# A change to a kernel

A Trainium2 kernel in raw Bass. Each change is traced through the code before it is run; then its result is given, and at the end why.

## The inputs

From the reference program:

~~~python
D_MODEL = 1024
BATCH = 1
SEQ = 1024
DEPTH = 1
DEC_BATCH = 8
DEC_SEQ = 4
PAST_LEN = 4096
PAGE_SIZE = 128
MIX_ATTN = D_MODEL // 2
N_HEADS = 8
HEAD_DIM = MIX_ATTN // N_HEADS
N_KV_HEADS = 2
GROUP = N_HEADS // N_KV_HEADS
CONV_CH = D_MODEL - MIX_ATTN
CONV_W = 31
CMP_BLOCK = 32
CMP_STRIDE = 16
CMP_HID = 2 * HEAD_DIM
SLC_BLOCK = 64
TOP_K = 16
WINDOW = 512
Q_BLOCK = 128
D_FF = 4 * D_MODEL
PLE_DIM = 256
Q_COLS = N_HEADS * HEAD_DIM
KV_COLS = 2 * N_KV_HEADS * HEAD_DIM
GATE_COLS = 3 * N_HEADS
CONV_COLS = 2 * CONV_CH
N_IN = Q_COLS + 3 * KV_COLS + GATE_COLS + CONV_COLS
EPS = 1e-6
NEG = -1e30
FORCE_BONUS = 1e4
kernel_name = "nsa_conformer_parallel_heads_step"
F32 = jnp.float32
~~~

The reference program's inputs, by name, type and shape:

~~~text
x_prompt: float32 [1, 1024, 1024]
x_sample: float32 [8, 4, 1024]
p_prompt: float32 [1, 1, 1024, 256]
p_sample: float32 [1, 8, 4, 256]
cache_cmp_kv: float32 [1, 320, 128, 2, 2, 64]
cache_slc_kv: float32 [1, 320, 128, 2, 2, 64]
cache_win_kv: float32 [1, 8, 512, 2, 2, 64]
state_conv: float32 [1, 8, 30, 512]
page_table: int32 [8, 32]
g_attn: float32 [1, 1024]
w_in: float32 [1, 1024, 2328]
w_cmp1: float32 [1, 2, 32, 64, 128]
w_cmp2: float32 [1, 2, 128, 64]
pe_cmp: float32 [1, 2, 32, 64]
conv_w: float32 [1, 31, 512]
conv_b: float32 [1, 512]
ln_conv_g: float32 [1, 512]
ln_conv_b: float32 [1, 512]
w_out: float32 [1, 1024, 1024]
g_mlp: float32 [1, 1024]
w_up: float32 [1, 1024, 4096]
w_down: float32 [1, 4096, 1024]
g_ple: float32 [1, 1024]
w_ple: float32 [1, 256, 1024]
w_ple_gate: float32 [1, 1024, 1024]
g_final: float32 [1024]
~~~

## The kernel

This version passes the check below. Parts that the changes do not touch are left out, as marked.

~~~python
from contextlib import ExitStack
import concourse.bass as bass
from concourse import mybir
ALU = mybir.AluOpType
ACT = mybir.ActivationFunctionType
AX_X = mybir.AxisListType.X
F32 = mybir.dt.float32
F32R = mybir.dt.float32r
I32 = mybir.dt.int32
ds = bass.ds
P = 128
D = 1024
KT = D // P
T = 1024
QB = T // P
# ... lines 16 to 23 left out
H, KVH, G, DH = 8, 2, 4, 64
# ... lines 25 to 53 left out
    def sem(self, name):
        s = self.nc.alloc_semaphore(name=name)
        self.sems.append(s)
        return s
# ... lines 58 to 71 left out
def build_program(nc, a):
    with ExitStack() as ctx:
# ... lines 74 to 96 left out
        c.gate_p = keep("gate_p", [P, QB, 3 * H])
        c.gate_s = keep("gate_s", [P, 2, 3])
        c.QB = keep("QB", [P, B, 32])
# ... lines 100 to 159 left out
PROJ_OFF = AREA
# ... lines 161 to 165 left out
REST_OFF = WRAW_OFF + 4096
# ... lines 167 to 172 left out
NR = QB + 1
X_BATCHES = ((0, 1, 2), (3, 4, 5), (6, 7, 8))
X_KEPT_ORDER = (0, 6, 7, 8, 2, 3, 4, 5, 1)
AUX = ([f"xn{r}" for r in range(NR)] + [f"xT{r}" for r in X_KEPT_ORDER[1:]] + ["state", "conv"] + [f"rows{r}" for r in range(NR)] + ["gate"])
# ... lines 177 to 185 left out
def aux(name):
    return AUX.index(name)
# ... lines 188 to 195 left out
def n_rows(r):
    return P if r < QB else SR
def sent(r):
    return (3 if r >= QB // 2 else 2) if r < QB else 2 + B
def sent_from(slot, upto):
    return 16 * sum(sent(r) for r in range(slot, upto + 1, 2))
def front(c):
# ... lines 203 to 205 left out
    c.V = c.at("V", [P, QB, 2, P], F32, B1_OFF)
# ... lines 207 to 212 left out
    xn = [c.at(f"xn{s}", [P, D], F32, B1_OFF + 4096 * s) for s in range(2)]
    junk = c.at("x_squares", [P, D], F32, B1_OFF + 8192)
    g_rows = c.at("g_rows", [P, D], F32, B1_OFF + 12288)
# ... lines 216 to 219 left out
    x_rows = [c.at(f"x_rows{r}", [P, D], F32, PROJ_OFF + 4096 * r) for r in range(NR)]
# ... lines 221 to 234 left out
    ss = c.at("x_sums", [P, NR], F32, REST_OFF + 1152)
    x_rstd = c.at("x_rstd", [P, NR], F32, REST_OFF + 1216)
# ... lines 237 to 261 left out
    g_loaded, g_spread, g_kept, x_loaded = c.sem("g_loaded"), c.sem("g_spread"), c.sem("g_rows_kept"), [c.sem(f"x_rows_loaded{r}") for r in range(NR)]
    squared, x_var, x_root, x_inv, scaled = c.sem("x_squared"), c.sem("x_var"), c.sem("x_root"), c.sem("x_inverse"), c.sem("x_scaled")
    x0_turned, x0_kept = c.sem("x_first_turned"), c.sem("x_first_kept")
    turned = [c.sem("bank_a_written"), c.sem("bank_b_written")]
# ... lines 266 to 276 left out
    raw_loaded = [[c.sem(f"raw_loaded_{queue}{s}") for s in range(4)] for queue in ("sp", "pool")]
# ... lines 278 to 287 left out
    with (nc.psum_tensor("ps_p0", [P, NCH, 512], F32) as ps0, nc.psum_tensor("ps_p1", [P, NCH, 512], F32) as ps1,
# ... lines 289 to 295 left out
        def both_read(eng, name):
            for half in range(2):
                eng.wait_ge(read[half], aux(name) + 1)
        def load_quad(eng, engine_type, part, g):
            s = g % 4
            if g == 0:
                eng.wait_ge(rows_sent[0], sent_from(0, QB - 2))
                eng.wait_ge(rows_sent[1], sent_from(1, QB - 1))
            elif g == 1:
                eng.wait_ge(turned[1], aux("rows8") + 1)
            elif g == 2:
                eng.wait_ge(conv_step, conv_taps)
                eng.wait_ge(s_new, CT)
                eng.wait_ge(turned[1], aux("conv") + 1)
# ... lines 310 to 322 left out
        def _(sp):
            def rows(r):
                src = a["x_prompt"][0, P * r:P * r + P, :] if r < QB else a["x_sample"].rearrange("b t f -> (b t) f")
                sp.dma_start(x_rows[r][0:n_rows(r), :], src).then_inc(x_loaded[r], 16)
# ... lines 327 to 334 left out
            def store_rows(r):
                both_read(sp, f"rows{r}")
                for e, (name_p, name_s) in enumerate(kv_out):
                    src = rowbuf[r % 2][:, KVC * e:KVC * e + KVC]
                    if r < QB:
# ... lines 340 to 348 left out
            for r in X_BATCHES[0]:
                rows(r)
            weights(0)
            for r in X_BATCHES[1]:
                rows(r)
            weights(1)
            for r in X_BATCHES[2]:
                rows(r)
# ... lines 357 to 402 left out
        def _(pool):
            nc.gpsimd.memset(c.ident[:], 0.0).then_inc(made, 1)
            nc.gpsimd.memset(c.ones[:], 1.0).then_inc(made, 1)
            nc.gpsimd.memset(c.eps[:], EPS).then_inc(made, 1)
            nc.gpsimd.memset(ss[:], 1.0).then_inc(made, 1)
            pool.wait_ge(made, 4)
            nc.gpsimd.affine_select(out=c.ident[:], in_=c.ident[:], compare_op=ALU.not_equal, fill=1.0,
                                    base=0, pattern=[[-1, P]], channel_multiplier=1).then_inc(made, 1)
            nc.gpsimd.iota(t_i[:, 0:H], pattern=[[-1, H]], base=126, channel_multiplier=0).then_inc(made, 1)
            nc.gpsimd.iota(t_i[:, 8:9], pattern=[[0, 1]], base=0, channel_multiplier=1).then_inc(made, 1)
            pool.wait_ge(made, 7)
            nc.gpsimd.iota(t_i[0:DH, 12:16], pattern=[[1, PAIRS]], base=127 + 1 - 3, channel_multiplier=0).then_inc(made, 1)
            pool.wait_ge(made, 8)
            nc.gpsimd.iota(t_i[DH:P, 12:16], pattern=[[1, PAIRS]], base=127 + 5 - 3, channel_multiplier=0).then_inc(made, 1)
            pool.wait_ge(made, 9)
            nc.gpsimd.memset(u[:, :, 0:HIST], 0.0).then_inc(u_zero, 1)
            nc.gpsimd.memset(c.QB[:], 0.0).then_inc(zeroed, 1)
            for n, name in enumerate(("g_attn", "g_mlp", "g_ple")):
                pool.dma_start(t_rows[n * KT:(n + 1) * KT, :], a[name].rearrange("o (k p) -> (o k) p", p=P)).then_inc(loaded, 16)
            pool.dma_start(t_rows[3 * KT:4 * KT, :], a["g_final"].rearrange("(k p) -> k p", p=P)).then_inc(loaded, 16)
            for n, name in enumerate(("conv_b", "ln_conv_g", "ln_conv_b")):
                pool.dma_start(t_rows[32 + n * CT:32 + (n + 1) * CT, :], a[name].rearrange("o (k p) -> (o k) p", p=P)).then_inc(loaded, 16)
            pool.dma_start(t_conv[:, :], a["conv_w"].rearrange("o w f -> (o w) f")).then_inc(loaded, 16)
            pool.dma_start(pe_rows[:, :], a["pe_cmp"].rearrange("o c (j e) d -> (o c j) (e d)", e=2)).then_inc(loaded, 16)
            pool.dma_start(c.pages[0:1, :], a["page_table"].rearrange("(o b) n -> o (b n)", o=1)).then_inc(pages_loaded, 16)
            for s in range(2):
                pool.dma_start(st_rows[s][0:4 * HIST, :], a["state_conv"][0, 4 * s:4 * s + 4].rearrange("b t f -> (b t) f")).then_inc(state_loaded, 16)
            for cc in range(2):
                pool.dma_start(w2[:, cc, :], a["w_cmp2"][0, cc]).then_inc(w2_loaded, 16)
            def send_x(r):
                m, n = X_KEPT_ORDER.index(r), n_rows(r)
                if m < 1:
                    pool.wait_ge(x0_kept, 2)
                else:
                    both_read(pool, f"xT{r}")
                for half in range(2):
                    slot = 2 * (m % 2) + half
                    pool.dma_start(x_spill[:, 4 * half:4 * half + 4, P * r:P * r + n], x_out[slot][:, :, 0:n]).then_inc(x_sent[slot], 16)
            send_x(0)
            pool.wait_ge(scaled, NR)
            nc.gpsimd.memset(c.Vn[:], 0.0).then_inc(zeroed, 1)
            nc.gpsimd.memset(c.VcP[:], 0.0).then_inc(zeroed, 1)
            pool.wait_ge(zeroed, 3)
            shape = [P, CT, B, NEW]
            y_s = c.y[:, :, T:R].rearrange("p k (b t) -> p k b t", t=NEW)
            def new_u(r):
                u_ready(pool, r)
                nc.gpsimd.tensor_copy(us[:, r, :, HIST:HIST + NEW], u[:, r, HIST + T:HIST + R].rearrange("p (b t) -> p b t", t=NEW)).then_inc(s_new, 1)
            def tap(k):
                if k == 0:
                    pool.wait_ge(s_new, CT)
                    both_read(pool, "state")
                    pool.wait_ge(masked, 10)
                else:
                    pool.wait_ge(s_added, k)
                w = c.conv_w[:, :, k:k + 1].rearrange("p k (o t) -> p k o t", o=1).to_broadcast(shape)
                nc.gpsimd.tensor_tensor(s_prod[k % 2][:], us[:, :, :, k:k + NEW], w, ALU.mult).then_inc(s_made, 1)
                pool.wait_ge(s_made, k + 1)
                other = y_s if k else c.conv_v[:, 0, :].rearrange("p (k o t) -> p k o t", o=1, t=1).to_broadcast(shape)
                nc.gpsimd.tensor_tensor(y_s, s_prod[k % 2][:], other, ALU.add).then_inc(s_added, 1)
            for r in X_KEPT_ORDER[1:]:
                send_x(r)
            for r in range(CT):
                new_u(r)
            for k in range(CW):
                tap(k)
            pool.wait_ge(pages_loaded, 16)
            for g in (2, 3):
                load_quad(pool, mybir.EngineType.Pool, 1, g)
            pool.wait_ge(W.done, NT)
            for s in range(2):
                nc.gpsimd.memset(Xhi[s][:, :, 128:NC + 2].bitcast(F32), 0.0).then_inc(padded, 1)
                nc.gpsimd.memset(Xlo[s][:, :, 128:NC + 2].bitcast(F32), 0.0).then_inc(padded, 1)
# ... lines 476 to 478 left out
        def _(act):
            act.dma_start(g_row[:], a["g_attn"]).then_inc(g_loaded, 16)
            def square(r):
                n = n_rows(r)
# ... lines 483 to 485 left out
                nc.scalar.activation(junk[0:n, :], x_rows[r][0:n, :], ACT.Square, accum_out=ss[0:n, r:r + 1]).then_inc(squared, 1)
            def root(r):
                n = n_rows(r)
                act.wait_ge(x_var, r + 1)
                nc.scalar.activation(x_rstd[0:n, r:r + 1], x_rstd[0:n, r:r + 1], ACT.Sqrt).then_inc(x_root, 1)
            def high(r):
                n = n_rows(r)
                for half in range(2):
                    act.wait_ge(turned[half], aux(f"xn{r}") + 1)
                    nc.scalar.activation(Ahi[:, 4 * half:4 * half + 4, P * r:P * r + n], small[half][:, 0:4 * n].rearrange("p (k n) -> p k n", n=n),
                                         ACT.Copy).then_inc(x_hi, 1)
            def keep_x(r):
                n, m = n_rows(r), X_KEPT_ORDER.index(r)
                for half in range(2):
# ... lines 500 to 502 left out
                    else:
                        act.wait_ge(turned[half], aux(f"xT{r}") + 1)
# ... lines 505 to 510 left out
            def keep_state():
                for s in range(2):
                    act.wait_ge(turned[s], aux("state") + 1)
                    nc.scalar.activation(us[:, :, 4 * s:4 * s + 4, 0:HIST], small[s][:, 0:480].rearrange("p (k b t) -> p k b t", k=CT, b=4),
                                         ACT.Copy).then_inc(read[s], 1)
            def keep_conv():
                for e in range(2):
                    act.wait_ge(turned[e], aux("conv") + 1)
                    nc.scalar.activation(crow[:, e, :], small[e][0:SR, :], ACT.Copy).then_inc(read[e], 1)
            def keep_rows(r):
                n = n_rows(r)
                if r >= 2:
                    act.wait_ge(rows_sent[r % 2], sent_from(r % 2, r - 2))
                if r == QB:
                    act.wait_ge(zeroed, 3)
                for half, (o, w) in enumerate(((0, 512), (512, 256))):
                    act.wait_ge(turned[half], aux(f"rows{r}") + 1)
                    values = c.V[:, r, half, :] if r < QB else c.Vn[0:SR, half, :]
                    nc.scalar.activation(rowbuf[r % 2][0:n, o:o + w], small[half][0:n, 0:w], ACT.Copy)
                    nc.scalar.activation(values, small[half][0:n, w - P:w], ACT.Copy).then_inc(read[half], 1)
            def epilogue(t):
# ... lines 532 to 538 left out
                elif kind == "q":
                    nc.scalar.activation(three(c.proj[:, n, :]), src, ACT.Copy, scale=c.qscale[:, n:n + 1]).then_inc(free[t % 2], 1)
# ... lines 541 to 543 left out
            def silu(n, k):
                if n in SILU_UNITS and k % 2 == 1:
                    act.wait_ge(ln_scaled, NCH)
                    t = 2 * SILU_UNITS.index(n) + k // 2
                    nc.scalar.activation(c.y[:, t, :], c.y[:, t, :], ACT.Silu, bias=c.conv_v[:, 2, t:t + 1],
                                         scale=c.conv_v[:, 1, t:t + 1]).then_inc(ln_done, 1)
# ... lines 550 to 590 left out
            for t in range(2, NT):
# ... lines 592 to 617 left out
                if t == 18:
# ... lines 619 to 621 left out
                    for e in range(KVH):
                        for g in range(G):
                            h = G * e + g
                            i = nc.scalar.activation(c.QB[DH * e:DH * e + DH, :, NEW * h:NEW * h + NEW],
# ... lines 626 to 667 left out
        def _(pe):
# ... lines 669 to 681 left out
            def begin(half, name):
                pe.wait_ge(read[half], aux(name))
            def side(name):
                kind, r = name.rstrip("0123456789"), name[len(name.rstrip("0123456789")):]
                r = int(r) if r else None
                if kind in ("xn", "xT"):
                    n = n_rows(r)
                    if kind == "xn":
                        pe.wait_ge(scaled, r + 1)
                    src = xn[r % 2] if kind == "xn" else x_rows[r]
                    for half in range(2):
                        if aux(name):
# ... lines 694 to 696 left out
                        mm.then_inc(turned[half], 1)
                elif kind == "state":
                    pe.wait_ge(state_loaded, 32)
                    for s in range(2):
# ... lines 701 to 703 left out
                        mm.then_inc(turned[s], 1)
                elif kind == "conv":
                    u_ready(pe, CT - 1)
                    for e, at in enumerate((HIST + T - SR, HIST + T)):
# ... lines 708 to 710 left out
                        mm.then_inc(turned[e], 1)
                else:
                    n = n_rows(r)
                    pe.wait_ge(free[1], 7)
                    pe.wait_ge(free[0], 7)
                    for half, tiles in enumerate(((KC, VC, KS, VS), (KW, VW))):
# ... lines 717 to 719 left out
                        mm.then_inc(turned[half], 1)
            def first_rows():
                pe.wait_ge(x_loaded[0], 16)
                for half in range(2):
                    for k in range(4):
                        mm = nc.tensor.transpose(ps0[:, 1 + half, P * k:P * k + P], x_rows[0][:, P * (4 * half + k):P * (4 * half + k) + P], c.ident[:])
# ... lines 726 to 751 left out
            pe.wait_ge(g_kept, 2)
# ... lines 753 to 757 left out
            for j in range(NCH):
                if j == NCH - 1:
                    pe.wait_ge(masked, 11)
                both_read(pe, f"xn{3 * j + 2}")
# ... lines 762 to 843 left out
            def norm(n):
# ... lines 845 to 850 left out
                elif 1 <= j <= NCH and step == 0:
                    pe.wait_ge(ln_added, 2 * j)
                    if j == 1:
                        pe.wait_ge(read[1], aux("rows8") + 1)
# ... lines 855 to 857 left out
            for n in range(NU):
# ... lines 859 to 865 left out
                if n == 1:
                    pe.wait_ge(free[0], 10)
                    begin(0, "gate")
                    for r in range(QB):
                        mm = nc.tensor.transpose(ps_a[:, 24 * r:24 * r + 24], gT[0:24, P * r:P * r + P], c.ident[0:24, 0:24])
                    mm.then_inc(turned[0], 1)
                if n >= 2:
                    layer2(n - 2)
            layer1(NU - 1, 0)
            layer1(NU - 1, 1)
            layer2(NU - 2)
            layer2(NU - 1)
        @block.vector
        def _(dve):
            V_ = nc.vector
            dve.wait_ge(made, 9)
            V_.tensor_scalar(c.slope[:].bitcast(I32), t_i[:, 0:H], 23, None, ALU.logical_shift_left).then_inc(masked, 1)
            V_.tensor_scalar(c.qscale[:].bitcast(I32), t_i[:, 12:16], 23, None, ALU.logical_shift_left).then_inc(masked, 1)
            V_.tensor_scalar(t_j[:, 0:1], t_i[:, 8:9], 2, 7, ALU.logical_shift_right, ALU.bitwise_and).then_inc(masked, 1)
            dve.wait_ge(masked, 3)
            V_.tensor_scalar(t_j[:, 1:2], t_j[:, 0:1], -1.0, 126.0, ALU.mult, ALU.add).then_inc(masked, 1)
            dve.wait_ge(masked, 4)
            V_.tensor_scalar(c.row_slope[:].bitcast(I32), t_j[:, 1:2], 23, None, ALU.logical_shift_left).then_inc(masked, 1)
            dve.wait_ge(masked, 5)
            V_.tensor_scalar(c.neg_slope[:], c.slope[:], -1.0, None, ALU.mult).then_inc(masked, 1)
            V_.tensor_scalar(c.neg_row_slope[:], c.row_slope[:], -1.0, None, ALU.mult).then_inc(masked, 1)
            def constants():
                dve.wait_ge(const_turned, 1)
                V_.tensor_copy(c.gains[:].rearrange("p a k -> p (a k)"), ps1[:, 2, 0:32]).then_inc(masked, 1)
                V_.tensor_copy(c.conv_v[:].rearrange("p a k -> p (a k)"), ps1[:, 2, 32:44]).then_inc(masked, 1)
                V_.tensor_copy(c.conv_w[:], ps1[:, 2, 64:64 + CT * 32].rearrange("p (k w) -> p k w", w=32)[:, :, 0:CW]).then_inc(masked, 1)
                V_.tensor_copy(peT[:], ps1[:, 2, 192:224]).then_inc(masked, 1)
            def variance(r):
                x = x_rstd[0:n_rows(r), r:r + 1]
                dve.wait_ge(squared, r + 1)
                V_.tensor_scalar(x, ss[0:n_rows(r), r:r + 1], 1.0 / D, EPS, ALU.mult, ALU.add).then_inc(x_var, 1)
                dve.wait_ge(x_root, r + 1)
                V_.reciprocal(x, x).then_inc(x_inv, 1)
                dve.wait_ge(x_inv, r + 1)
            def scale(r):
                n = n_rows(r)
                if r >= 2:
                    dve.wait_ge(turned[1], aux(f"xn{r - 2}") + 1)
                if r == 0:
                    dve.wait_ge(g_kept, 2)
                V_.scalar_tensor_tensor(out=xn[r % 2][0:n, :], in0=x_rows[r][0:n, :], scalar=x_rstd[0:n, r:r + 1], in1=g_rows[0:n, :],
                                        op0=ALU.mult, op1=ALU.mult).then_inc(scaled, 1)
            def low(r):
                n = n_rows(r)
                for half in range(2):
                    dve.wait_ge(x_hi, 2 * r + half + 1)
                    x = (slice(0, P), slice(4 * half, 4 * half + 4), slice(P * r, P * r + n))
                    V_.tensor_tensor(Alo[x], small[half][:, 0:4 * n].rearrange("p (k n) -> p k n", n=n), Ahi[x].bitcast(F32),
                                     ALU.subtract).then_inc(read[half], 1)
            done = [0] * CT
            steps = [0]
            last = [None] * CT
            def tap():
                ks = [k for k in range(CT) if ready[0] > k and done[k] < CW]
                if not ks:
                    return
                k = min(ks, key=lambda k: (-1 if last[k] is None else last[k], k))
                n = done[k]
                y, x, w = c.y[:, k, 0:T], u[:, k, n:n + T], c.conv_w[:, k, n:n + 1]
                if n == 0:
                    if k == 0:
                        dve.wait_ge(u_zero, 1)
                    u_ready(dve, k)
                    dve.wait_ge(masked, 10)
                    i = V_.tensor_scalar(y, x, w, c.conv_v[:, 0, k:k + 1], ALU.mult, ALU.add)
                else:
                    dve.wait_ge(conv_step, last[k] + 1)
                    i = V_.scalar_tensor_tensor(out=y, in0=x, scalar=w, in1=y, op0=ALU.mult, op1=ALU.add)
                i.then_inc(conv_step, 1)
                last[k] = steps[0]
                steps[0] += 1
                done[k] += 1
            ready = [0]
            def gated(t):
                n = TILES[t][1]
                dve.wait_ge(free[(t - 1) % 2], (t - 1) // 2 + 1)
                dve.wait_ge(W.done, t + 1)
                x = three(u[:, n, HIST:HIST + R])
                V_.tensor_tensor(x, ps[t % 2][:, :, 0:CH], x, ALU.mult).then_inc(free[t % 2], 1)
                ready[0] = n + 1
            def weights_low(t):
                dve.wait_ge(W.hi_ready, t + 1)
                V_.tensor_tensor(W.lo[t % 2][:], W.raw[0][:], W.hi[t % 2][:].bitcast(F32), ALU.subtract).then_inc(W.lo_ready, 1)
            for half in range(2):
                dve.wait_ge(g_spread, half + 1)
                V_.tensor_copy(g_rows[:, 512 * half:512 * half + 512], small[half][:]).then_inc(g_kept, 1)
            def normed(r):
                variance(r)
                scale(r)
            for r in range(3):
                normed(r)
            low(0)
            weights_low(0)
            low(1)
            normed(3)
            low(2)
            normed(4)
            weights_low(1)
            low(3)
            normed(5)
            for r in range(4, 7):
                low(r)
                normed(r + 2)
                if r == 5:
                    constants()
            low(7)
            low(8)
            for t in range(1, NT):
                if t > 1:
                    tap()
                if t + 1 < NT:
                    weights_low(t + 1)
                for m in range(0 if t == 1 else 6 if TILES[t][0] == "a" else 7):
                    tap()
                if TILES[t][0] == "a":
                    gated(t)
                if t == 12:
                    dve.wait_ge(w1_hi, 1)
                    V_.tensor_tensor(w1lo[0][:], w1raw[0][:], w1hi[0][:].bitcast(F32), ALU.subtract).then_inc(w1_lo, 1)
            while steps[0] < conv_taps:
                tap()
            def lo(n, k):
                v = turns_before(n) + k
# ... lines 994 to 1026 left out
            def norm(n):
                j, step = divmod(n - FIRST_NORM, 3)
                if 0 <= j < NCH:
# ... lines 1030 to 1034 left out
                    if step == 0:
                        if j:
                            dve.wait_ge(ln_var, j)
                        else:
                            dve.wait_ge(s_added, CW)
                            dve.wait_ge(conv_step, conv_taps)
                            dve.wait_ge(rows_sent[0], sent_from(0, QB))
                            dve.wait_ge(rows_sent[1], sent_from(1, QB))
                        added(c.y[:, :, part], 2 * j + 1)
                    elif step == 1:
                        dve.wait_ge(ln_summed, j + 1)
                        V_.scalar_tensor_tensor(out=c.y[:, :, part], in0=ps_a[:, 0:CH].rearrange("p (o n) -> p o n", o=1).to_broadcast([P, CT, CH]),
                                                scalar=-1.0 / C, in1=c.y[:, :, part], op0=ALU.mult, op1=ALU.add).then_inc(ln_centred, 1)
# ... lines 1048 to 1050 left out
                if 1 <= j <= NCH and step == 0:
                    dve.wait_ge(ln_var, j)
                    V_.tensor_scalar(rs[:, CH * j - CH:CH * j], ps_b[:, 0:CH], 1.0 / C, EPS, ALU.mult, ALU.add).then_inc(ln_stat, 1)
            def norm_scale(n, k):
# ... lines 1055 to 1061 left out
                else:
                    dve.wait_ge(ln_stat, NCH + 2 + j)
                    V_.tensor_tensor(c.y[:, :, part], c.y[:, :, part], rs[:, part].rearrange("p (o n) -> p o n", o=1).to_broadcast([P, CT, CH]),
                                     ALU.mult).then_inc(ln_scaled, 1)
# ... lines 1066 to 1082 left out
            for n in range(NU):
# ... lines 1084 to 1095 left out
                if n == 2:
                    dve.wait_ge(turned[0], aux("gate") + 1)
                    dve.wait_ge(g_moved, 48)
                    V_.tensor_copy(c.gate_p[:].rearrange("p q g -> p (q g)"), ps_a[:, 0:24 * QB]).then_inc(gate_kept, 1)
# ... lines 1100 to 1104 left out
class NextNorm:
    def __init__(self, c, name, gain, x_ready, sq, before=0):
        self.c, self.gain, self.sq = c, gain, sq
        self.x_ready, self.before = x_ready, before
# ... lines 1109 to 1112 left out
    def act(self, act, j, s):
# ... lines 1114 to 1117 left out
        nc.scalar.activation(c.Ahi2[:, ds(j, 1), :].rearrange("p o r -> p (o r)"), x, ACT.Copy,
                             scale=c.gains[:, self.gain, ds(j, 1)]).then_inc(self.hi, 1)
        nc.scalar.activation(self.sq[s][:], x, ACT.Square).then_inc(self.sq_ready, 1)
    def dve(self, dve, j, s):
        c, nc = self.c, self.c.nc
        after(dve, self.hi, j + 1)
        nc.vector.scalar_tensor_tensor(out=c.Alo2[:, ds(j, 1), :].rearrange("p o r -> p (o r)"), in0=c.xT[:, ds(j, 1), :].rearrange("p o r -> p (o r)"),
                                       scalar=c.gains[:, self.gain, ds(j, 1)],
                                       in1=c.Ahi2[:, ds(j, 1), :].rearrange("p o r -> p (o r)").bitcast(F32), op0=ALU.mult, op1=ALU.subtract).then_inc(self.lo, 1)
# ... lines 1127 to 1134 left out
class InverseRms:
# ... lines 1136 to 1148 left out
    def dve(self, dve, ps):
        for j in range(NCH):
            dve.wait_ge(self.summed, j + 1)
            self.c.nc.vector.tensor_scalar(self.out[:, CH * j:CH * j + CH], ps[:, self.banks[j], 0:CH], 1.0 / D, EPS, ALU.mult, ALU.add).then_inc(self.stat, 1)
# ... lines 1153 to 1186 left out
GRP, ROWS = 4, 32
# ... lines 1188 to 1200 left out
def attend(c, ps):
    nc, a = c.nc, c.a
    S = [c.at(f"S{i}", [P, KVH, width_of(i)], F32, S_OFF + 2 * S_PLACE[i]) for i in range(QB)]
# ... lines 1204 to 1255 left out
    UNITS = [(g, i) for g in range(G) for i in range(QB)]
# ... lines 1257 to 1334 left out
    exp_done, sums_kept, inv_ready, scaled = c.sem("exp_done"), c.sem("sums_kept"), c.sem("inv_ready"), c.sem("scaled")
# ... lines 1336 to 1361 left out
    def on_pool(pool):
# ... lines 1363 to 1402 left out
        for n, (g, i) in enumerate(UNITS):
            pool.wait_ge(inv_ready, n + 1)
            for br, e in SCALE_ORDER:
# ... lines 1406 to 1408 left out
                nc.gpsimd.tensor_scalar(x, x, inv[:, n % 3, 3 * e + br:3 * e + br + 1], c.gate_p[:, i, H * br + h:H * br + h + 1],
                                        ALU.mult, ALU.mult).then_inc(scaled, 1)
# ... lines 1411 to 1413 left out
    def on_pe(pe):
# ... lines 1415 to 1427 left out
        def qk(n, ch):
# ... lines 1429 to 1431 left out
            for br, k0, w in CHUNKS[n][ch]:
                for e in range(KVH):
                    rows = slice(DH * e, DH * e + DH)
                    w0 = P * max(0, i - 4)
                    keys = c.KcP[rows, :] if br == 0 else c.proj[rows, KS, k0:k0 + w] if br == 1 else c.proj[rows, KW, w0 + k0:w0 + k0 + w]
                    mm = nc.tensor.matmul(ps_S[:, s + e, off:off + w], c.q[rows, g, P * i:P * i + P], keys, start=True, stop=True)
                off += w
            mm.then_inc(qk_done, 1)
        def turn(k):
            n, b0 = groups[k]
            blocks = BLOCKS[n][b0:b0 + 2]
            pe.wait_ge(scaled, 6 * n + max({1: 2, 2: 4, 0: 6}[br] for br, _, _ in blocks))
# ... lines 1444 to 1448 left out
        def pv(k):
# ... lines 1450 to 1453 left out
            for j, (br, kb, _) in enumerate(BLOCKS[n][b0:b0 + 2]):
                for e in range(KVH):
                    rows = slice(DH * e, DH * e + DH)
                    v = c.VcP[:, rows] if br == 0 else c.V[:, kb, br - 1, rows]
                    mm = nc.tensor.matmul(ps_O[rows, 0:P], v, PTs[k % 4][:, P * (2 * j + e):P * (2 * j + e) + P],
# ... lines 1459 to 1461 left out
        def first_scores(gr):
            s = score_banks(("f", gr))
            for bb in range(GRP):
                b = GRP * gr + bb
                rows = slice(ROWS * bb, ROWS * bb + ROWS)
                nc.tensor.matmul(ps_S[rows, s, 0:256], c.QB[:, b, :], c.KcS[:, b, :], start=True, stop=True)
                nc.tensor.matmul(ps_S[rows, s, 256:256 + SR], c.QB[:, b, :], c.KnT[:, 0, :], start=True, stop=True)
                mm = nc.tensor.matmul(ps_S[rows, s, 256 + SR:256 + 2 * SR], c.QB[:, b, :], c.KnT[:, 1, :], start=True, stop=True)
# ... lines 1470 to 1482 left out
        def quad_scores(z):
# ... lines 1484 to 1486 left out
            for bb in range(GRP):
                mm = nc.tensor.matmul(ps_S[ROWS * bb:ROWS * bb + ROWS, s, :], c.QB[:, GRP * group_of(z) + bb, :], KT_[bb][:], start=True, stop=True)
# ... lines 1489 to 1502 left out
        def quad_values(z):
# ... lines 1504 to 1510 left out
            for j in range(4):
                for bb in range(GRP):
                    rows = slice(ROWS * bb, ROWS * bb + ROWS)
                    mm = nc.tensor.matmul(ps[rows, 0:P], PTq[:, j, rows], page(2 * z + bb // 2, bb, j)[:, P:2 * P],
                                          start=(j == 0), stop=(j == 3 and not more))
            for j, v in enumerate(more):
                for bb in range(GRP):
                    rows = slice(ROWS * bb, ROWS * bb + ROWS)
                    mm = nc.tensor.matmul(ps[rows, 0:P], PTn[:, j, rows], v(GRP * gr + bb), start=False, stop=(j == len(more) - 1))
# ... lines 1520 to 1562 left out
    def on_act(act):
        def exps(n, ch):
            g, i = UNITS[n]
            for br in [p[0] for p in CHUNKS[n][ch]]:
# ... lines 1567 to 1570 left out
                for e in range(KVH):
                    act.wait_ge(score_read, scored(("p", n, ch), e, br))
                    x = S[i][:, e, a0:a0 + w]
                    nc.scalar.activation(x, x, ACT.Exp, bias=mn[:, n % 3, e, br, part:part + 1], scale=-1.0,
# ... lines 1575 to 1592 left out
        def quad_exps(z):
# ... lines 1594 to 1596 left out
            if place(z) < 2:
                e = 1 - place(z)
                x = Snew[:, e, 0:SR]
                nc.scalar.activation(x, x, ACT.Exp, bias=shift, scale=slope, accum_out=part_sum[:, z % 2, 1:2]).then_inc(sx_done, 1)
            else:
                nc.scalar.activation(alpha[:, z % 2:z % 2 + 1], mx[:, place(z) - 1:place(z)], ACT.Exp, bias=shift, scale=slope).then_inc(sx_done, 1)
            nc.scalar.activation(Ss[z % 2][:], Ss[z % 2][:], ACT.Exp, bias=shift, scale=slope, accum_out=part_sum[:, z % 2, 0:1]).then_inc(sx_done, 1)
# ... lines 1604 to 1607 left out
        for n in range(NU):
            for j, share in enumerate(with_step(n)):
# ... lines 1610 to 1628 left out
                if gr is not None:
                    act.wait_ge(cmp_ready, gr + 1)
                    nc.scalar.activation(Pc[:], Pc[:], ACT.Exp, bias=nm[:, 2:3], scale=c.row_slope[:, 0:1], accum_out=csum[:, 0:1]).then_inc(cmp_exp, 1)
# ... lines 1632 to 1648 left out
    def on_dve(dve):
        V_ = nc.vector
# ... lines 1651 to 1693 left out
        def constants():
# ... lines 1695 to 1701 left out
            link(V_.tensor_scalar(win_out[:], D64[:, 0:4], 0.0, NEG, ALU.is_le, ALU.mult), 0)
            link(V_.tensor_scalar(Dcmp[:], Dcmp[:], tok, None, ALU.subtract), 0)
            link(V_.tensor_scalar(t_m[:], Dcmp[:], 0.0, NEG, ALU.is_gt, ALU.mult), 0)
            link(V_.tensor_tensor(Dcmp[:], Dcmp[:], t_m[:], ALU.add), 0)
            link(V_.tensor_scalar(t_tok[:], t_tok[:], tok, None, ALU.subtract), 0)
            for gr in range(2):
# ... lines 1708 to 1710 left out
                link(V_.scalar_tensor_tensor(out=Dn[:, gr, :], in0=t_m[:, 0:SR], scalar=NEG, in1=t_tok[:], op0=ALU.mult, op1=ALU.add), 0)
            link(V_.tensor_scalar(t_m[:, 0:P], t_g1[:], key, None, ALU.is_equal), 0)
            link(V_.scalar_tensor_tensor(out=Gm[:], in0=t_g2[:], scalar=tok, in1=t_m[:, 0:P], op0=ALU.is_equal, op1=ALU.mult), 0)
            assert n_link[0] == COLS
        def first_scores(gr):
# ... lines 1716 to 1721 left out
            V_.tensor_scalar(nm[:, 2:3], mx[:, 11:12], CLAMP, c.neg_row_slope[:, 0:1], ALU.max, ALU.mult).then_inc(cmp_ready, 1)
        def block_sums(gr):
# ... lines 1724 to 1726 left out
            link(V_.tensor_scalar(Pc[:], Pc[:], csum[:, 0:1], None, ALU.mult))
            link(V_.tensor_reduce(imp[:], Pc[:].rearrange("p (j x) -> p j x", x=4), AX_X, ALU.add))
            V_.tensor_tensor(imp[:, 1:64], imp[:, 1:64], Pc[:, 3:252:4], ALU.add).then_inc(imp_ready, 1)
        def choose(gr):
# ... lines 1731 to 1736 left out
            link(V_.tensor_scalar(selb[gr][:], left2[:, 0:64], -1e29, NEG, ALU.is_gt, ALU.mult))
            V_.tensor_tensor(selb[gr][:], selb[gr][:], block_at[:], ALU.add).then_inc(selected, 1)
        def quad_scores(z):
# ... lines 1740 to 1745 left out
            V_.tensor_scalar(nm[:, z % 2:z % 2 + 1], mx[:, to:to + 1], c.neg_row_slope[:, 0:1], None, ALU.mult).then_inc(max_ready, 1)
        def quad_sums(z):
# ... lines 1748 to 1750 left out
            if place(z) == 0:
                link(V_.tensor_tensor(lsum[:, 1:2], s, part_sum[:, z % 2, 1:2], ALU.add))
                link(V_.reciprocal(lsum[:, 1:2], lsum[:, 1:2]))
                link(V_.tensor_tensor(wt[:, 1:2], lsum[:, 1:2], c.gate_s[:, gr, 2:3], ALU.mult))
                V_.tensor_scalar(Pc[:], Pc[:], c.gate_s[:, gr, 0:1], None, ALU.mult)
                V_.tensor_scalar(Snew[:, 1, 0:SR], Snew[:, 1, 0:SR], wt[:, 1:2], None, ALU.mult)
                V_.tensor_scalar(Ss[z % 2][:], Ss[z % 2][:], wt[:, 1:2], None, ALU.mult).then_inc(win_scaled, 1)
            elif place(z) == 1:
                link(V_.tensor_tensor(lsum[:, 0:1], s, part_sum[:, z % 2, 1:2], ALU.add))
            else:
                link(V_.scalar_tensor_tensor(out=lsum[:, 0:1], in0=lsum[:, 0:1], scalar=alpha[:, z % 2:z % 2 + 1], in1=s, op0=ALU.mult, op1=ALU.add))
        def add_values(z):
# ... lines 1763 to 1767 left out
            else:
                V_.scalar_tensor_tensor(out=Oacc[:], in0=Oacc[:], scalar=alpha[:, z % 2:z % 2 + 1], in1=ps, op0=ALU.mult, op1=ALU.add).then_inc(kept[1], 1)
            dve.wait_ge(kept[1], keeps[turn_no["o", z]])
        def join(gr):
            link(V_.reciprocal(wt[:, 0:1], lsum[:, 0:1]))
            link(V_.tensor_tensor(wt[:, 0:1], wt[:, 0:1], c.gate_s[:, gr, 1:2], ALU.mult))
            V_.scalar_tensor_tensor(out=Oacc[:], in0=Oacc[:], scalar=wt[:, 0:1], in1=Orest[:], op0=ALU.mult, op1=ALU.add).then_inc(joined, 1)
# ... lines 1775 to 1842 left out
HID_OFF = AREA
# ... lines 1844 to 1952 left out
def mlp(c, ps):
# ... lines 1954 to 1957 left out
    W, before = c.W_mlp, c.W_out
# ... lines 1959 to 1969 left out
    p_rows = c.at("p_rows", [P, QB, PLE], F32, HID_OFF + 8448)
# ... lines 1971 to 2047 left out
    def on_pe(pe):
        def turn_p(q):
# ... lines 2050 to 2052 left out
            for r in range(2 * q, min(2 * q + 2, QB + 1)):
                n, src = (P, p_rows[:, r, :]) if r < QB else (SR, p_last[:])
# ... lines 2055 to 2079 left out
    def on_dve(dve):
        def ups(t, s, i, slot, j):
# ... lines 2082 to 2084 left out
            nc.vector.scalar_tensor_tensor(out=three(sq[s][:]), in0=banks[s][:, :, 0:CH], scalar=0.0, in1=three(c.rstd[:]),
                                           op0=ALU.max, op1=ALU.mult).then_inc(W.free, 1)
            after(dve, h_hi, n + 1)
            nc.vector.tensor_tensor(Hlo[:, slot, j, :], sq[s][:], Hhi[:, slot, j, :].bitcast(F32), ALU.subtract).then_inc(h_lo, 1)
        def keep_p(q):
            dve.wait_ge(p_turned, q + 1)
            src = ps[:, SPARE[q % 2], :]
            if q < QB // 2:
# ... lines 2093 to 2096 left out
        def downs(t, s, i, slot, j, last):
            after(dve, W.done, t + 1)
            x = c.xT[:, j, :]
            after(dve, W.free, t - 11)
            nc.vector.tensor_tensor(three(x), banks[s][:, :, 0:CH], three(x), ALU.add).then_inc(W.free, 1)
            if last and j >= 1:
                N.dve(dve, j - 1, (j - 1) % 2)
            if last and j >= 3:
                keep_p(j - 3)
        rms.dve(dve, ps)
        schedule(dve, ups, downs)
        N.dve(dve, KT - 1, 1)
    c.p_turned, c.n_down = p_turned, 12 * NG
    return on_sp, on_pool, on_act, on_pe, on_dve
PARTS = ((0, 768, ((0, 384), (384, 768))), (768, R, ((768, R),)))
USES = [(0, r, r) for r in range(KT)] + [(1, r, 6 + n) for n, r in enumerate((6, 7, 5, 4, 3, 2, 1, 0))]
NUSE = len(USES)
def embedding(c, ps):
    nc, a = c.nc, c.a
    PK = PLE // P
    plw_hi = c.at("plw_hi", [P, PK, D], F32R, HID_OFF + 16896)
    plw_lo = c.at("plw_lo", [P, PK, D], F32R, HID_OFF + 50688)
    Phi = c.at("Phi", [P, PK, R], F32R, HID_OFF + 8448)
    Plo = c.at("Plo", [P, PK, R], F32R, HID_OFF + 33792)
    rstd = c.at("rstd_ple", [P, R], F32, HID_OFF + 58880)
    sg = [c.at(f"ple_gate{s}", [P, 768], F32, HID_OFF + 25088 + 3072 * s) for s in range(2)]
    rows = [c.at(f"y_rows{s}", [P, D], F32, HID_OFF + (0, 4096, 42240, 46336)[s]) for s in range(4)]
    rs = c.at("y_rs", [P, NR], F32, HID_OFF + 31232)
    W, before, ssq, sq = c.W_ple, c.W_mlp, c.rstd, c.sq
    rms = InverseRms(c, "n2", rstd, c.N_mlp, (2, 3, 2))
    plw_split, plw_ready, p_hi, p_lo = c.sem("plw_hi_ready"), c.sem("plw_lo_ready"), c.sem("p_hi"), c.sem("p_lo")
    g_done, e_done, g_read, e_read = c.sem("gate_done"), c.sem("embedding_done"), c.sem("gate_read"), c.sem("embedding_read")
    sig, x_added, sq_ready, x_scaled, ssq_added = c.sem("gate_sigmoid"), c.sem("g_x_added"), c.sem("g_squared"), c.sem("g_x_scaled"), c.sem("g_sq_added")
    stat_done, stat, turned, kept_a, kept_v = c.sem("f_summed"), c.sem("f_stat"), c.sem("f_turned"), c.sem("f_kept_act"), c.sem("f_kept_dve")
    out = [c.sem(f"f_out{s}") for s in range(4)]
    gate = a["w_ple_gate"].rearrange("o (k p) n -> p (o k) n", p=P)
    FIRST_ROW = KT + 2
    row_of = lambda n: n - FIRST_ROW if n >= FIRST_ROW else None
    TURN_BANKS, SUM_BANK = (1, 5, 3), 2
    def gate_banks(n):
        part = USES[n][0]
        return ((0, 1), (4, 5))[n % 2] if part == 0 else ((0,), (4,))[n % 2]
    def embedding_banks(n):
        return (6, 7) if USES[n][0] == 0 else ((6,), (7,))[n % 2]
    def columns(n):
        a0, a1, _ = PARTS[USES[n][0]]
        return slice(a0, a1)
    def width(n):
        return PARTS[USES[n][0]][1] - PARTS[USES[n][0]][0]
    def pieces(n, banks):
        chunks = PARTS[USES[n][0]][2]
        w = chunks[0][1] - chunks[0][0]
        return ps[:, banks[0]:banks[-1] + 1, 0:w]
    def cut(n, ap):
        return ap.rearrange("p (j w) -> p j w", j=len(PARTS[USES[n][0]][2]))
    def on_sp(sp):
        def load(t):
            r = next(r for _, r, u in USES if u == t)
            W.load(sp, t, t % 2, [((slice(0, P),), gate[:, :, P * r:P * r + P])])
        def store(r):
            sp.wait_ge(kept_a, r + 1)
            sp.wait_ge(kept_v, r + 1)
            dst = a["y_prompt"][0, P * r:P * r + P, :] if r < QB else a["y_sample"].rearrange("b t f -> (b t) f")
            sp.dma_start(dst, rows[r % 4][0:n_rows(r), :]).then_inc(out[r % 4], 16)
        for t in range(2, 11):
            load(t)
        for r in range(NR):
            store(r)
            if 11 + r < KT + 6:
                load(11 + r)
        for s in range(4):
            sp.wait_ge(out[s], 16 * len(range(s, NR, 4)))
        sp.wait_ge(c.stored, c.n_stored)
    def on_pool(pool):
        def add(n):
            pool.wait_ge(sq_ready, n + 1)
            x, s = ssq[:, columns(n)], sq[n % 2][:, 0:width(n)]
            if n in (0, KT):
                if n == 0:
                    pool.wait_ge(rms.stat, NCH)
                nc.gpsimd.tensor_tensor(x, s, c.eps[:].to_broadcast([P, width(n)]), ALU.add).then_inc(ssq_added, 1)
            else:
                pool.wait_ge(ssq_added, n)
                nc.gpsimd.tensor_tensor(x, x, s, ALU.add).then_inc(ssq_added, 1)
        pool.wait_ge(plw_split, 1)
        nc.gpsimd.tensor_tensor(plw_lo[:], c.ple_raw[:], plw_hi[:].bitcast(F32), ALU.subtract).then_inc(plw_ready, 1)
        for n in range(NUSE):
            if 1 <= n < KT - 1:
                W.split_lo(pool, n + 1, (n + 1) % 2)
            if n:
                add(n - 1)
        add(NUSE - 1)
    def on_act(act):
        def high(t):
            last = max(n for n in range(NUSE) if USES[n][2] == t - 2)
            act.wait_ge(W.loaded[t % 2], 16 * (t // 2 + 1))
            act.wait_ge(g_done, last + 1)
            nc.scalar.activation(W.hi[t % 2][:], W.raw[t % 2][:], ACT.Copy).then_inc(W.hi_ready, 1)
        def gated(n):
            act.wait_ge(g_read, n + 1)
            x = sg[n % 2][:, 0:width(n)]
            nc.scalar.activation(x, x, ACT.Sigmoid).then_inc(sig, 1)
        def next_norm(n):
            r = USES[n][1]
            act.wait_ge(x_added, n + 1)
            after(act, ssq_added, n - 1)
            x = c.xT[:, r, columns(n)]
            nc.scalar.activation(sq[n % 2][:, 0:width(n)], x, ACT.Square).then_inc(sq_ready, 1)
            nc.scalar.activation(x, x, ACT.Copy, scale=c.gains[:, 3, r:r + 1]).then_inc(x_scaled, 1)
        def roots(part):
            for r0, r1, n in ((0, 6, P),) if part == 0 else ((6, QB, P), (QB, NR, SR)):
                act.wait_ge(stat, 1 if part == 0 else 5)
                nc.scalar.activation(rs[0:n, r0:r1], rs[0:n, r0:r1], ACT.Sqrt).then_inc(stat, 1)
        def row(r):
            n = n_rows(r)
            act.wait_ge(turned, 2 * r + 1)
            act.wait_ge(stat, 3 if r < 6 else 9)
            if r >= 4:
                act.wait_ge(out[r % 4], 16 * (r // 4))
            nc.scalar.activation(rows[r % 4][0:n, 0:512], ps[0:n, TURN_BANKS[2 * r % 3], :], ACT.Copy, scale=rs[0:n, r:r + 1]).then_inc(kept_a, 1)
        act.wait_ge(c.p_kept, 5)
        nc.scalar.activation(Phi[:], c.pT[:], ACT.Copy).then_inc(p_hi, 1)
        act.wait_ge(c.ple_loaded, 16)
        act.wait_ge(before.done, c.n_down)
        nc.scalar.activation(plw_hi[:], c.ple_raw[:], ACT.Copy).then_inc(plw_split, 1)
        rms.act(act)
        for n in range(NUSE):
            if 1 <= n < KT - 1:
                high(n + 1)
            elif n >= KT + 1 and n - 1 < KT + 6:
                high(n - 1)
            gated(n)
            if n:
                next_norm(n - 1)
            if n == FIRST_ROW - 1:
                roots(0)
            r = row_of(n)
            if r is not None:
                row(r)
        next_norm(NUSE - 1)
        roots(1)
        for r in range(6, NR):
            row(r)
    def on_pe(pe):
        def gate_product(n):
            part, r, t = USES[n]
            chunks = PARTS[part][2]
            pe.wait_ge(W.hi_ready, t + 1)
            if n < 2:
                pe.wait_ge(before.free, c.n_down - 1 + n)
            else:
                pe.wait_ge(g_read, n - 1)
            for k in range(KT):
                if n == 0:
                    pe.wait_ge(c.N_mlp.lo, k + 1)
# ... lines 2252 to 2280 left out
        def sums(part):
            pe.wait_ge(ssq_added, KT * (part + 1))
            for r in range(6) if part == 0 else range(6, NR):
                n = n_rows(r)
                mm = nc.tensor.matmul(ps[0:n, SUM_BANK, r:r + 1], ssq[:, P * r:P * r + n], c.ones[:, 0:1], start=True, stop=True)
            mm.then_inc(stat_done, 1)
        def row(r):
            n = n_rows(r)
            if r in (0, 6):
                pe.wait_ge(x_scaled, KT if r == 0 else NUSE)
            for half in range(2):
                m = 2 * r + half
                if m >= 3:
                    last = m - 3
                    pe.wait_ge((kept_a, kept_v)[last % 2], last // 2 + 1)
                for k in range(4):
                    mm = nc.tensor.transpose(ps[0:n, TURN_BANKS[m % 3], P * k:P * k + P], c.xT[:, 4 * half + k, P * r:P * r + n], c.ident[:])
                mm.then_inc(turned, 1)
# ... lines 2299 to 2303 left out
                sums(0)
            r = row_of(n)
            if r is not None:
                row(r)
        embedding_product(NUSE - 1)
        sums(1)
        for r in range(6, NR):
            row(r)
    def on_dve(dve):
        V_ = nc.vector
        def gated(n):
            dve.wait_ge(g_done, n + 1)
            after(dve, x_added, n - 1)
            V_.tensor_tensor(cut(n, sg[n % 2][:, 0:width(n)]), pieces(n, gate_banks(n)), cut(n, rstd[:, columns(n)]), ALU.mult).then_inc(g_read, 1)
        def embedded(n):
            dve.wait_ge(sig, n + 1)
            dve.wait_ge(e_done, n + 1)
            x = sg[n % 2][:, 0:width(n)]
            V_.tensor_tensor(cut(n, x), pieces(n, embedding_banks(n)), cut(n, x), ALU.mult).then_inc(e_read, 1)
            dve.wait_ge(e_read, n + 1)
            y = c.xT[:, USES[n][1], columns(n)]
            V_.tensor_tensor(y, y, x, ALU.add).then_inc(x_added, 1)
        def stats(part):
            dve.wait_ge(stat_done, part + 1)
            blocks = ((0, 6, P),) if part == 0 else ((6, QB, P), (QB, NR, SR))
            for r0, r1, n in blocks:
                V_.tensor_scalar(rs[0:n, r0:r1], ps[0:n, SUM_BANK, r0:r1], 1.0 / D, EPS, ALU.mult, ALU.add).then_inc(stat, 1)
            dve.wait_ge(stat, 2 if part == 0 else 7)
            for r0, r1, n in blocks:
                V_.reciprocal(rs[0:n, r0:r1], rs[0:n, r0:r1]).then_inc(stat, 1)
        def row(r):
            n = n_rows(r)
            dve.wait_ge(turned, 2 * r + 2)
            dve.wait_ge(stat, 3 if r < 6 else 9)
            if r >= 4:
                dve.wait_ge(out[r % 4], 16 * (r // 4))
            V_.tensor_scalar(rows[r % 4][0:n, 512:1024], ps[0:n, TURN_BANKS[(2 * r + 1) % 3], :], rs[0:n, r:r + 1], None, ALU.mult).then_inc(kept_v, 1)
        dve.wait_ge(p_hi, 1)
        V_.tensor_tensor(Plo[:], c.pT[:], Phi[:].bitcast(F32), ALU.subtract).then_inc(p_lo, 1)
        rms.dve(dve, ps)
        for n in range(NUSE):
            if n >= KT + 1 and n - 1 < KT + 6:
                t = n - 1
                dve.wait_ge(W.hi_ready, t + 1)
                V_.tensor_tensor(W.lo[t % 2][:], W.raw[t % 2][:], W.hi[t % 2][:].bitcast(F32), ALU.subtract).then_inc(W.lo_ready, 1)
            gated(n)
            if n:
                embedded(n - 1)
            if n == FIRST_ROW - 1:
                stats(0)
            r = row_of(n)
            if r is not None:
                row(r)
        embedded(NUSE - 1)
        stats(1)
        for r in range(6, NR):
            row(r)
    return on_sp, on_pool, on_act, on_pe, on_dve
INPUTS = ("x_prompt", "x_sample", "p_prompt", "p_sample", "cache_cmp_kv", "cache_slc_kv", "cache_win_kv", "state_conv",
          "page_table", "g_attn", "w_in", "w_cmp1", "w_cmp2", "pe_cmp", "conv_w", "conv_b", "ln_conv_g", "ln_conv_b",
          "w_out", "g_mlp", "w_up", "w_down", "g_ple", "w_ple", "w_ple_gate", "g_final")
OUTPUTS = (("y_prompt", (1, T, D)), ("y_sample", (B, NEW, D)),
           ("prompt_cmp", (1, 1, T, 2, KVH, DH)), ("prompt_slc", (1, 1, T, 2, KVH, DH)),
           ("prompt_win", (1, 1, WIN, 2, KVH, DH)), ("prompt_conv", (1, 1, HIST, C)),
           ("sample_cmp", (1, B, NEW, 2, KVH, DH)), ("sample_slc", (1, B, NEW, 2, KVH, DH)),
           ("sample_win", (1, B, WIN, 2, KVH, DH)), ("sample_conv", (1, B, HIST, C)))
def kernel(**inputs):
    import numpy as _np
    import concourse.bacc as _bacc
    from concourse import mybir as _mybir
    from concourse.bass_utils import run_bass_kernel_spmd as _run
# ... lines 2375 to 2385 left out
~~~

## The check

Each version is built for the chip and then run in the instruction-level simulator with its race detector on. The run must end, and the outputs must be finite and agree with the reference within bounds. A version can fail by a data race, a semaphore race, a deadlock, NaN or inf, wrong values, a read of memory that it has not written, or a refusal by the build. The simulator fills memory that was never written with NaN and refuses most reads of bytes that still belong to an earlier tile.

## Change 1, to the kernel above

~~~diff
--- before.py
+++ after.py
@@ -438,7 +438,20 @@
                 for half in range(2):
                     slot = 2 * (m % 2) + half
                     pool.dma_start(x_spill[:, 4 * half:4 * half + 4, P * r:P * r + n], x_out[slot][:, :, 0:n]).then_inc(x_sent[slot], 16)
+            def scale(r):
+                n = n_rows(r)
+                pool.wait_ge(x_inv, r + 1)
+                if r >= 2:
+                    pool.wait_ge(turned[1], aux(f"xn{r - 2}") + 1)
+                if r == 0:
+                    pool.wait_ge(g_kept, 2)
+                nc.gpsimd.scalar_tensor_tensor(out=xn[r % 2][0:n, :], in0=x_rows[r][0:n, :], scalar=x_rstd[0:n, r:r + 1], in1=g_rows[0:n, :],
+                                        op0=ALU.mult, op1=ALU.mult).then_inc(scaled, 1)
+            for r in range(6):
+                scale(r)
             send_x(0)
+            for r in range(6, NR):
+                scale(r)
             pool.wait_ge(scaled, NR)
             nc.gpsimd.memset(c.Vn[:], 0.0).then_inc(zeroed, 1)
             nc.gpsimd.memset(c.VcP[:], 0.0).then_inc(zeroed, 1)
@@ -901,15 +914,6 @@
                 V_.tensor_scalar(x, ss[0:n_rows(r), r:r + 1], 1.0 / D, EPS, ALU.mult, ALU.add).then_inc(x_var, 1)
                 dve.wait_ge(x_root, r + 1)
                 V_.reciprocal(x, x).then_inc(x_inv, 1)
-                dve.wait_ge(x_inv, r + 1)
-            def scale(r):
-                n = n_rows(r)
-                if r >= 2:
-                    dve.wait_ge(turned[1], aux(f"xn{r - 2}") + 1)
-                if r == 0:
-                    dve.wait_ge(g_kept, 2)
-                V_.scalar_tensor_tensor(out=xn[r % 2][0:n, :], in0=x_rows[r][0:n, :], scalar=x_rstd[0:n, r:r + 1], in1=g_rows[0:n, :],
-                                        op0=ALU.mult, op1=ALU.mult).then_inc(scaled, 1)
             def low(r):
                 n = n_rows(r)
                 for half in range(2):
@@ -956,7 +960,6 @@
                 V_.tensor_copy(g_rows[:, 512 * half:512 * half + 512], small[half][:]).then_inc(g_kept, 1)
             def normed(r):
                 variance(r)
-                scale(r)
             for r in range(3):
                 normed(r)
             low(0)
~~~

### Trace

1. The diff in order:
   - Hunk 1 (Pool): adds `scale(r)`, which waits on `x_inv`, `turned[1]` and `g_kept`. It reads `x_rows[r]`, `x_rstd` and `g_rows`, writes `xn[r % 2]` and increments `scaled`. Trips 0-5 stand before `send_x(0)`, trips 6-8 after it.
   - Hunk 2 (DVE): removes `dve.wait_ge(x_inv, r + 1)` and the DVE `scale` with its two waits.
   - Hunk 3 (DVE): `normed(r)` is now only `variance(r)`.

2. Is each input written before Pool reads it? For r=0, Pool waits `x_inv >= 1`. That increment follows `x_root >= 1`, then `x_var >= 1`, then `squared >= 1`, and the Square read `x_rows[0]`. `g_kept >= 2` follows both DVE copies of 512 columns into `g_rows`. For r=8, `x_inv >= 9` covers column 8, with rows limited to SR by `n_rows(8)`. Nine DVE reciprocals give exactly 9. All reads are covered.

3. Can `xn` be overwritten too early? r=0 and r=1 fill slots 0 and 1. r=2 returns to slot 0 behind `turned[1] >= aux("xn0") + 1 = 1`. r=5 takes slot 1 behind `aux("xn3") + 1 = 4`, and r=8 takes slot 0 behind 7. `turned[1]` belongs to the second half, and the tensor-engine page says matmuls complete in program order, so the first half is also finished. The moved wait guards the slot as before.

4. What did the removed `x_inv` wait guard on DVE? The next DVE work is `variance(r+1)`, on another column of `x_rstd`, or `low`, on `small`, `Ahi` and `Alo`. Neither reads column r. The reciprocal itself still waits on `x_root`. Nothing left on DVE reads that value in the printed lines.

5. Did later DVE writes depend on `scale` having been in the DVE stream? `low(r)` waits on `x_hi`, which `high(r)` raises after `turned` for `xn{r}`, which follows `pe.wait_ge(scaled, r + 1)`. After `low(8)` all nine scales are therefore ordered before DVE taps and `gated`. Before that, DVE writes `W.lo`, the constants and `Alo`; some of their addresses are in lines left out. `c.V` overlies 8192 bytes of both `xn` slots, but its writer waits on `turned` at `rows0`, later than all `xn` entries.

6. Is there a cycle through `send_x(0)`? Pool runs scales 0-5, then waits `x0_kept >= 2`. Scale 5 needs transposes of `xn3`, whose bank reuse needs `low(2)`. DVE order is `normed` 0-2, `low(0)`, `weights_low(0)`, `low(1)`, `normed(3)`, `low(2)`, `normed(4)`, so `x_inv` 4 and 5 arrive without needing Pool's `send_x(0)`. `normed(5)` comes after `low(3)`, which needs scale 3 only, so scale 5 is fed.

7. Could `x0_kept` itself need scale 6? `first_rows` transposes `x_rows[0]` from its load alone into `ps0` banks 1 and 2. The product loop reaches its second chunk after `both_read(pe, "xn5")` and would write the first of those banks, so the keep naturally belongs before xn6. The ACT placement is in lines left out. No printed edge makes it depend on scale 6.

8. Do Pool's earlier instructions block? It has waits on `made` only, then DMA issues with no wait. `made` reaches 9 through Pool's own work. `x_sent` is increased by sends after the first; `send_x(6)` and later were already behind `scaled >= 9`, so their order relative to all scales is unchanged. `Vn` and `VcP` memsets also stay behind 9.

9. Is the new instruction fit for Pool? All operands are SBUF fp32 starting at partition 0; PSUM is not touched. Each core handles its native 16 partitions, so the Trainium skill's GPSIMD warning about consecutive instructions reading another core's partitions is not met. The printed Pool code uses `tensor_tensor` and `tensor_scalar` with pointer scalars, never `scalar_tensor_tensor`. The Trainium skill does not say whether Pool accepts that form, so a build refusal remains open.

10. Does any `scaled` wait gain a second producer? In `front`, only Pool increments it now, in order 1 to 9; `attend` creates its own semaphore. PE's thresholds and Pool's own wait keep one source.

11. Forecast: ordering holds in the printed lines. The riskiest new access is Pool's rewrite of `xn[r % 2]`, closed by `pool.wait_ge(turned[1], aux(f"xn{r - 2}") + 1)`. The remaining risks are acceptance of the opcode on Pool, then the hidden ACT order around `x0_kept`. A pass is the likelier result.

Verdict before the run: it passes the check (chance of passing: 62 in 100).

### Result

The version was refused by the build.

~~~text
ValueError: I-2248: Engine Pool is invalid for TensorScalarPtr instruction. Must be DVE. A scalar_tensor_tensor runs only on the Vector engine (DVE), and the compiler refuses the program. Use nc.vector.scalar_tensor_tensor
  line 105, in build_program: front(c)
  line 402, in front: @block.gpsimd
  line 451, in _: scale(r)
  line 448, in scale: nc.gpsimd.scalar_tensor_tensor(out=xn[r % 2][0:n, :], in0=x_rows[r][0:n, :], scalar=x_rstd[0:n, r:r + 1], in1=g_rows[0:n, :],
~~~

## Trying a fix

Step 9 left this open: I-2248 rejects Pool's `nc.gpsimd.scalar_tensor_tensor` at line 448, the only such call printed. Repair: printed Pool forms `tensor_scalar` and `tensor_tensor`, joined by `made` counts from 10, since the second reads the first's `xn`; `made` otherwise ends at 9.

~~~diff
--- before.py
+++ after.py
@@ -446,6 +446,7 @@
                 if r == 0:
                     pool.wait_ge(g_kept, 2)
-                nc.gpsimd.scalar_tensor_tensor(out=xn[r % 2][0:n, :], in0=x_rows[r][0:n, :], scalar=x_rstd[0:n, r:r + 1], in1=g_rows[0:n, :],
-                                        op0=ALU.mult, op1=ALU.mult).then_inc(scaled, 1)
+                nc.gpsimd.tensor_scalar(xn[r % 2][0:n, :], x_rows[r][0:n, :], x_rstd[0:n, r:r + 1], None, ALU.mult).then_inc(made, 1)
+                pool.wait_ge(made, 10 + r)
+                nc.gpsimd.tensor_tensor(xn[r % 2][0:n, :], xn[r % 2][0:n, :], g_rows[0:n, :], ALU.mult).then_inc(scaled, 1)
             for r in range(6):
                 scale(r)
~~~

The product keeps its order, and `scaled` still rises once per row, after the final write. Extra increments of `made` come after Pool's own wait for 9, so earlier waits on at most 9 stay sound. Remaining risks are a left-out use of `made`, a hidden reader that relied on DVE order, and a cycle through `x0_kept` in left-out ACT lines, since scales 6 to 8 stand behind `send_x(0)`. A pass is more likely. Chance of passing: 77 in 100.

The patched version passed the check.

The run confirms that the split product builds and passes; the patched version was not run on a chip. The patch cures the fault for the check and keeps all nine scales on Pool. It gives up the single fused instruction: each row now takes two, with a wait on `made` between them. The pass does not show how ACT's left-out lines order `x0_kept`.

## Why change 1 failed

The rule comes from the build's message: a `scalar_tensor_tensor` is legal on the Vector engine alone. A per-partition scalar is not what bars the instruction from Pool: `attend` issues `nc.gpsimd.tensor_scalar` with two of them, and the patched version uses one. Before the change the product was `V_.scalar_tensor_tensor` in DVE's stream, which met the rule. Semaphore values play no part in the refusal.

On a chip. The build refuses this version, so no program exists and nothing reaches a chip.

The trace in hindsight. Step 9 met the deciding place and left it open: "a build refusal remains open". The last step still called a pass likelier. In the passing kernel each printed `scalar_tensor_tensor` goes through `nc.vector` or `V_`, while Pool's printed arithmetic is `tensor_tensor`, `tensor_scalar` and `tensor_copy`. That pattern is evidence rather than proof, but it deserved more weight against the ordering steps.

Step 8 is wrong in a detail. It says `x_sent` "is increased by sends after the first", but `send_x(0)` has m = 0 and itself adds 16 to each of `x_sent[0]` and `x_sent[1]`.

Step 4's list of what follows on DVE is incomplete: `weights_low(1)` comes right after `normed(4)`, and `constants()` right after `normed(7)`. Neither reads `x_rstd`, so its conclusion stands. Step 6 also leaves out `weights_low(1)`, which stands before `low(3)` on DVE. Step 7's "naturally belongs" is an inference about ACT's order, not a printed edge. The refused build exercised none of this ordering. The patched version, with the same loops around `send_x(0)`, ran to its end with no race reported, so the check found neither the cycle nor the early overwrite that steps 3, 6 and 7 looked for.

To carry over. When a compute instruction moves from DVE to Pool, check that Pool accepts that exact instruction form before tracing semaphores: a `scalar_tensor_tensor` is refused there, even though `tensor_tensor` and `tensor_scalar` with pointer scalars stand on Pool in the same kernel.
